# A change to a kernel

A Trainium2 kernel in raw Bass. Each change is traced through the code before it is run; then its result is given, and at the end why.

## The inputs

From the reference program:

~~~python
D_MODEL = 1024
BATCH = 1
SEQ = 256
DEPTH = 2
DEC_BATCH = 8
DEC_SEQ = 4
PAST_LEN = 1024
PAGE_SIZE = 128
N_EVEN = (DEPTH + 1) // 2
N_ODD = DEPTH // 2
D_FF = 2816
EPS = 1e-6
H_A = 8
DH_A = 64
H_IDX = 16
D_IDX = 64
TOPK_MAX = 256
IDX_Q_BLOCK = 64
H_B = 8
DH_B = 64
R_DECAY = 64
R_AAA = 64
R_GATE = 128
D_B_IN = 3 * H_B * DH_B + R_DECAY + R_AAA + R_GATE
LNX_EPS = 64e-5
H_C = 4
DK_C = 64
DV_C = 128
ROPE_BASE = 10000.0
H_D = 4
DK_D = 64
DV_D = 128
CONV_W = 4
CHUNK = 64
D_AB_IN = 3 * H_A * DH_A + H_IDX * D_IDX + D_IDX + H_IDX + D_B_IN
D_AB_OUT = H_A * DH_A + H_B * DH_B
D_CD_IN = 2 * H_C * DK_C + 2 * H_C * DV_C + 2 * H_D * DK_D + 2 * H_D * DV_D + 2 * H_D
D_CD_OUT = H_C * DV_C + H_D * DV_D
kernel_name = 'hybrid_dsa_rwkv7_retnet_mlstm_step'
F32 = jnp.float32
~~~

The reference program's inputs, by name, type and shape:

~~~text
x_prompt: float32 [1, 256, 1024]
x_sample: float32 [8, 4, 1024]
cache_k: float32 [1, 80, 128, 8, 64]
cache_v: float32 [1, 80, 128, 8, 64]
cache_kidx: float32 [1, 80, 128, 64]
state_rwkv: float32 [1, 8, 8, 64, 64]
state_shift: float32 [1, 8, 1792]
state_ret: float32 [1, 8, 4, 64, 128]
state_mlstm_C: float32 [1, 8, 4, 128, 64]
state_mlstm_n: float32 [1, 8, 4, 64]
state_mlstm_m: float32 [1, 8, 4]
state_conv: float32 [1, 8, 3, 512]
page_table: int32 [8, 8]
norm_g: float32 [2, 6, 1024]
ffn_wg: float32 [2, 2, 1024, 2816]
ffn_wu: float32 [2, 2, 1024, 2816]
ffn_wd: float32 [2, 2, 2816, 1024]
ab_w_in: float32 [1, 1024, 4432]
ab_w_out: float32 [1, 1024, 1024]
kidx_g: float32 [1, 64]
rwkv_mu: float32 [1, 1792]
rwkv_w0: float32 [1, 512]
rwkv_w2: float32 [1, 64, 512]
rwkv_a0: float32 [1, 512]
rwkv_a2: float32 [1, 64, 512]
rwkv_g2: float32 [1, 128, 512]
rwkv_kk: float32 [1, 512]
rwkv_ka: float32 [1, 512]
rwkv_rk: float32 [1, 8, 64]
rwkv_lnx_g: float32 [1, 512]
rwkv_lnx_b: float32 [1, 512]
cd_w_in: float32 [1, 1024, 3080]
cd_w_out: float32 [1, 1024, 1024]
ret_gn: float32 [1, 4, 128]
conv_w: float32 [1, 4, 512]
conv_b: float32 [1, 512]
mlstm_if_b: float32 [1, 2, 4]
mlstm_gn: float32 [1, 4, 128]
~~~

## The kernel

This version passes the check below. Parts that the changes do not touch are left out, as marked.

~~~python
from collections import namedtuple
from contextlib import ExitStack
import numpy as np
import concourse.bass as bass
from concourse import mybir
F32 = mybir.dt.float32
I32 = mybir.dt.int32
ALU = mybir.AluOpType
ACT = mybir.ActivationFunctionType
AX_X = mybir.AxisListType.X
P = 128
D_MODEL, D_FF = 1024, 2816
KT = D_MODEL // P
FT = D_FF // P
TP = 256
NB, TS = 8, 4
NS = NB * TS
NT = TP + NS
# ... lines 19 to 27 left out
        self.nc, self.ctx, self.ins, self.outs = nc, ctx, ins, outs
# ... lines 29 to 35 left out
        self.stores = 0
# ... lines 37 to 61 left out
        self.stored = sem("stored")
# ... lines 63 to 142 left out
def split_pair(c, dve, first, u, i=0):
# ... lines 144 to 232 left out
class Tail:
# ... lines 234 to 264 left out
    def act(self, act, bank):
        c = self.c
        f2 = 1.0 / (self.factor * self.factor)
        act.wait_ge(c.post_sum, self.done + 1)
        act.activation(self.sd[:, :], bank[:, 0:QT], ACT.Sqrt, scale=f2 / D_MODEL,
                       bias=c.eps[:, 0:1] if f2 == 1 else c.eps[:, 1:2]).then_inc(c.post_sd, 1)
# ... lines 271 to 277 left out
    def dve(self, dve):
# ... lines 279 to 286 left out
        def scaled(n0, n1):
            r = c.banks[1][:, 0:NT].rearrange("p (a t) -> p a t", a=1).to_broadcast([P, n1 - n0, NT])
            c.links["dve"] += 1
            dve.tensor_tensor(self.t[:, n0:n1], self.yg[:, n0:n1], r, ALU.mult).then_inc(c.chain["dve"], 1)
# ... lines 291 to 378 left out
    first, first_down = c.pairs, c.downs
# ... lines 380 to 537 left out
        for half in range(2):
# ... lines 539 to 574 left out
def project_values(c, pe, pair, tile_done, tiles=(0, 1, 2), ks=range(KT)):
    pe.wait_ge(c.pair_split, pair + 2)
    for i in tiles:
        t0, n = TOK[i]
        for k in ks:
            cols = slice(t0, t0 + n)
# ... lines 581 to 590 left out
CH = 5
L = 64
NP_ = CH * L
# ... lines 594 to 601 stand in the diff
    S = {}
    for n in ("mix_loaded", "rows_loaded", "par_loaded", "state_loaded", "shift_ready", "mixed", "lora_in", "lora_sum", "lora_out", "ld_done", "w_done",
              "kk_sq", "kk_sum", "kk_max", "root_done", "inverse_done", "kk_all", "ar_done", "bk_done", "prod_done", "sv_done",
# ... lines 605 to 607 left out
        S[n] = c.stage_sem(n + "_rk")
    mu = par[:, 0:14]
    w0, a0, kkw, ka, rk, lng, lnb, omka = (par[:, 14 + 4 * j:18 + 4 * j] for j in range(8))
    wa2 = idx.cmask[:, :, :].rearrange("p a n -> p (a n)")
    shiftT = idx.shared_cols[:, 0:14 * NB].rearrange("p (j b) -> p j b", b=NB)
    seg = c.rstd
# ... lines 614 to 621 stand in the diff
    AR = spare[:, 2 * HP * NP_:4 * HP * NP_].rearrange("p (a h n) -> p a h n", a=2, h=HP)
    BK = spare[:, 0:2 * HP * NP_].rearrange("p (h c a l) -> p h c a l", h=HP, c=CH, a=2)
    BKt = spare[:, 4 * HP * NP_:4 * HP * NP_ + CH * HP * P].rearrange("p (c h n) -> p c h n", c=CH, h=HP)
    G = c.down[:, :].rearrange("p s k m -> p (s k m)")[:, 0:CH * 2 * HP * P].rearrange("p (c q h n) -> p c q h n", c=CH, q=2, h=HP)
    MATS = CH * HP * L
# ... lines 627 to 633 stand in the diff
    pair_rows = spare[0:8, MATS:MATS + HP * P].rearrange("p (h n) -> p h n", h=HP)
    I0 = spare[:, MATS + HP * P:MATS + HP * P + 2 * HP * L].rearrange("p (h a n) -> p h a n", h=HP, a=2)[:, :, :, 0:NS]
    gmask = spare[:, 2048:2048 + 2 * P].rearrange("p (a n) -> p a n", a=2)
    av, Gt = ymix[:, 4:8], c.xscratch2[:, HP:2 * HP]
    spare = c.xscratch2[:, :].rearrange("p k t -> p (k t)")
    RHS, STt, RS = (spare[:, o:o + HP * L].rearrange("p (h l) -> p h l", h=HP) for o in (0, HP * L, 2 * HP * L))
    spare = pages[:, :].rearrange("p j n -> p (j n)")
    s0t = z[:, Z_R:Z_V].rearrange("p a t -> p (a t)")[:, 0:NB * HP * L].rearrange("p (b h l) -> p b h l", b=NB, h=HP)
# ... lines 642 to 648 stand in the diff
        return slice(q * 64, q * 64 + 64)
    def bc(ap, shape):
        return ap.to_broadcast(shape)
    def first_loads(pool):
        pool.wait_ge(A["wi_done"], 1)
        pool.wait_ge(A["ip_rel"], 16)
        for dst, src in ((par[:, 0:14 + 7 * HP], "rk_par"), (shiftT, "shiftT"), (seg[:, :], "seg"), (pair_cols, "pair_cols"), (bmask, "bmask"),
                         (id2, "id2"), (amask, "amask"), (gmask, "gmask")):
            pool.dma_start(dst, c.ins[src]).then_inc(S["mix_loaded"], 16)
    def lora_loads(pool):
        pool.wait_ge(A["mp_done"], 1)
        pool.dma_start(wa2, c.ins["wa2"]).then_inc(S["mix_loaded"], 16)
    def zeros(pool):
        pool.wait_ge(A["kv_used"], NB + 3)
        pool.memset(AR[:, :, :, NT:NP_], 0.0).then_inc(S["zeroed"], 1)
        pool.memset(BK[:, :, 4, :, NS:L], 0.0).then_inc(S["zeroed"], 1)
        pool.wait_ge(A["kv_used"], NB + 4)
        pool.memset(U[:, :, :, :, :], 0.0).then_inc(S["zeroed"], 1)
    def restricted_keys(pool):
        pool.wait_ge(S["x_out"], N_POWERS)
        for h in range(HP):
            pool.tensor_tensor(BKb[:, h], BKt[:, 4, h].rearrange("p (a n) -> p a n", a=1).to_broadcast([P, NB, P]),
                               bmask.rearrange("p (b a) -> p b a", a=1).to_broadcast([P, NB, P]), ALU.mult).then_inc(S["ub_done"], 1)
    def sample_decays(pool):
        for h in range(HP):
# ... lines 674 to 685 stand in the diff
        sp.wait_ge(S["shift_ready"], 1)
        sp.dma_start(c.outs["shift"], zlast[:, :, :]).then_inc(out.slot_free, 16)
        sp.wait_ge(S["dve_grp"], 15)
        send_pairs(c, sp, c.ins["w_ab_out"], 0, 1)
        sp.wait_ge(S["st_out"], 4)
        c.store(sp, c.outs["rwkv_p"], ST[:, 1])
        sp.wait_ge(S["y_sum"], 5)
        sp.wait_ge(S["ub_done"], HP)
# ... lines 694 to 715 stand in the diff
        ln(dve.tensor_scalar(e1, e1, -EXP_HALF, None, ALU.mult))
# ... lines 717 to 749 stand in the diff
    def chunks(dve, ln):
# ... lines 751 to 771 left out
        for it in range(1, 6):
# ... lines 773 to 796 left out
                dve.tensor_tensor(ST[:, 0], ps, wc, ALU.mult).then_inc(S["st_out"], 1)
# ... lines 798 to 800 left out
                dve.tensor_tensor(ST[:, c_ % 2], STt[:, :, :], wc, ALU.mult).then_inc(S["st_out"], 1)
# ... lines 802 to 841 left out
        dve.reciprocal(rows8, rows8).then_inc(S["inverse_done"], 1)
        sample_state(2)
        split_pair(c, dve, out.first, 1)
        for h in range(HP):
            dve.wait_ge(S["var_all"], h + 1)
            dve.tensor_tensor(f3[:, h], f3[:, h], B[2 + h % 2][:, 0:NT], ALU.mult).then_inc(S["var_used"], 1)
            dve.wait_ge(S["var_used"], h + 1)
            dve.tensor_tensor(ymix[:, 4 + h], f3[:, h], f1[:, h], ALU.add).then_inc(out.ymix_made, 1)
# ... lines 850 to 852 left out
        sample_state(3)
# ... lines 854 to 881 stand in the diff
            act.activation(Gt[:, h], free[h][:, 0:NT], ACT.Copy).then_inc(S["lora_out"], 1)
        act.wait_ge(S["zeroed"], 3)
# ... lines 884 to 897 left out
        for it in range(1, 6):
            src, dst = (it - 1) % 2, it % 2
# ... lines 900 to 934 left out
        for h in range(HP):
            act.wait_ge(S["yc_done"], h + 1)
            act.activation(f2[:, h], e2[:, h], ACT.Square).then_inc(S["yc_sq"], 1)
        act.wait_ge(S["i0_sum"], 2)
        act.activation(rows8, B[6][0:8, 0:NT], ACT.Sqrt, scale=1.0 / 64, bias=c.eps[0:8, 3:4]).then_inc(S["root_done"], 1)
        act.wait_ge(S["var_all"], HP)
        for h in range(HP):
            act.wait_ge(out.ymix_made, 2 + h)
# ... lines 943 to 952 stand in the diff
            mm = pe.matmul(B[1][0:8, 0:NT], pair_cols[:, h], f2[:, h], start=(h == 0), stop=(h == HP - 1))
        mm.then_inc(S["kk_sum"], 1)
# ... lines 955 to 974 stand in the diff
                pe.wait_ge(S["act_out"], c_ - 2)
# ... lines 976 to 981 left out
    def chunk_products(pe):
        pe.wait_ge(S["bk_done"], 1)
# ... lines 984 to 1022 left out
        for it in range(1, 6):
            src, dst = (it - 1) % 2, it % 2
# ... lines 1025 to 1148 left out
        def spread(h):
            if h >= 2:
                pe.wait_ge(S["var_used"], h - 1)
            pe.matmul(B[2 + h % 2][:, 0:NT], pair_rows[:, h], rows8, start=True, stop=True).then_inc(S["var_all"], 1)
# ... lines 1153 to 1161 left out
                out.product(pe, n, k_)
        for k_ in range(4, KT):
# ... lines 1164 to 1171 stand in the diff
N_POWERS = 1 + len(GROUPS[0]) + 4 * len(GROUPS[1])
NEG = -1.0e30
TAKEN = -3.0e38
KP = 64
KS = 256
# ... lines 1177 to 1183 stand in the diff
class IndexKeys:
    def __init__(self, c, ctx):
        self.table = c.sb("table", [1, NB * NPG], I32, ctx=ctx)
        self.keys = c.sb("index_keys", [P, NB, PAST], ctx=ctx)
        self.table_loaded, self.landed = c.stage_sem("table_loaded"), c.stage_sem("index_keys_landed")
        self.par_loaded = c.stage_sem("par_loaded_ds")
# ... lines 1190 to 1196 left out
        self.numbers = {}
    def read_numbers(self, sp, c, *sequences):
        for b in sequences:
            self.numbers[b] = [sp.value_load(self.table[0:1, bass.ds(b * NPG + j, 1)], min_val=0, max_val=c.n_pool - 1) for j in range(NPG)]
def dsa_stage(c, z, vtok, ymix, ymix_lo, idx, pre, joined):
    nc = c.nc
    npairs, stream, first = 16, c.ins["w_ab"], c.pairs
    assert first % RING == 2
    z_done, v_sum, rt_ready, v_done = (
        c.stage_sem(n + "_ab") for n in ("z_done", "v_sum", "rt_ready", "v_done"))
    c.limit = nc.sbuf_top
    S = {n: c.stage_sem(n + "_ds") for n in (
        "ki_sq", "ki_sum", "ki_sd", "ki_done", "wi_done", "qi_done", "qz_zero", "qz_done",
        "ip_sum", "ip_rel", "ip_acc", "is_sum", "is_rel", "is_used", "is_out",
        "tp_max", "tp_rep", "mp_done", "q_moved", "ts_max", "ts_rep", "ms_done",
        "sp_sum", "ri_done", "nb_done", "sp_exp", "pn_done", "pt_sum", "pt_out", "op_sum", "op_out",
        "ks_sum", "ks_out", "mb_sum", "mb_done", "ss_nb", "ss_exp", "ss_norm", "st_sum", "st_out", "pv_sum", "pv_out", "kv_used")}
    kv_landed = [c.stage_sem(f"kv_landed{i}") for i in range(6)]
    S["par_loaded"] = idx.par_loaded
    with ExitStack() as ctx:
# ... lines 1217 to 1224 left out
        shared = sb("shared", [P, 160 + 1536 + 16 + 2 * KEYS])
        early = ymix[:, 0:4].rearrange("p a t -> p (a t)")
# ... lines 1227 to 1229 left out
        qz = shared[:, 672:1696].rearrange("p (b h n) -> p b h n", b=NB, h=HP)
        iss, rank = (shared[0:NS, 1712 + i * KEYS:1712 + (i + 1) * KEYS] for i in range(2))
        zlast = sb("zlast", [P, 14, 1 + NB])
        spare = c.down[:, :].rearrange("p s k m -> p (s k m)")
# ... lines 1234 to 1257 left out
        rk = recurrence(c, z, ymix, ymix_lo, idx, S, par, zlast, shared, eight_pages, two_pages, joined)
        KEY_SLOTS = (0, 1, 2, 3, 0, 1, 2, 3)
        KEY_LOADS = (1, 1, 1, 1, 2, 2, 2, 2)
        VALUE_SLOTS = (4, 5, 0, 1, 2, 3, 4, 5)
        VALUE_LOADS = (1, 1, 3, 3, 3, 3, 2, 2)
# ... lines 1263 to 1268 left out
        B = c.banks
        q, k, qz_src, ki = z[:, 0:4], z[:, 4:8], z[:, 8:16], z[:, 30]
        def half(u):
            return slice(u * 64, u * 64 + 64)
        def quarter(s):
            return slice(s * NS, s * NS + NS)
        def sync(sp):
            def load(src, b, slot, js=range(NPG)):
                for j in js:
                    sp.dma_start(page_of(slot, j),
                                 c.ins[src][bass.ds(idx.numbers[b][j], 1)].rearrange("a p n -> (a p) n")).then_inc(kv_landed[slot], 16)
            def load_halves(src, b, slots_of, used):
                for u in range(2):
                    sp.wait_ge(S["kv_used"], used - 1 + u)
                    for e in range(2):
                        load(src, b + e, slots_of[b + e], range(4 * u, 4 * u + 4))
            send_pair_loop(c, sp, stream, RING, 3)
            send_pairs(c, sp, stream, 16, 2)
            for dst, src in ((idx.kidg[:, :], "kidg"), (idx.cmask[:, :, :], "cmask"), (idx.nmask[:, :], "nmask"), (idx.nmask32[:, :], "nmask32"),
                             (idx.esel[:, :], "esel"), (idx.wmask[:, :, :], "wmask"), (idx.bsel[:, :, :], "bsel")):
                sp.dma_start(dst, c.ins[src]).then_inc(idx.par_loaded, 16)
            sp.wait_ge(idx.table_loaded, 16)
            idx.read_numbers(sp, c, 0, 1, 2, 3)
            sp.wait_ge(c.pair_done, first + npairs)
# ... lines 1293 to 1311 stand in the diff
                    load("cache_k", b, KEY_SLOTS[b], range(4 * u, 4 * u + 4))
            for u in range(2):
                sp.wait_ge(S["kv_used"], 6 + 2 * u)
# ... lines 1315 to 1318 left out
            sp.wait_ge(c.stored, 48)
# ... lines 1320 to 1324 left out
        def gpsimd(pool):
            pool.wait_ge(z_done, 1)
            pool.memset(qi[:, :, :, :, :], 0.0).then_inc(S["qz_zero"], 1)
            pool.wait_ge(c.pair_done, first + npairs + 2)
            pool.wait_ge(S["qz_zero"], 1)
            pool.memset(qz[:, :, :, :], 0.0).then_inc(S["qz_zero"], 1)
            rk.first_loads(pool)
            pool.wait_ge(S["is_out"], 2)
            for s in range(4):
# ... lines 1334 to 1339 stand in the diff
        def tensor(pe):
            def values_in(i, ks):
                project_values(c, pe, first + npairs, lambda i, mm: mm.then_inc(*((v_sum, 1) if i < 2 else (c.pair_done, 2))), (i,), ks)
            def index_scores(i):
                if i >= 2:
                    pe.wait_ge(S["ip_rel"], 2 * i - 2)
                for e in range(2):
                    for t in range(2):
                        p_ = (i + t) % 2
# ... lines 1349 to 1357 left out
            pe.wait_ge(S["par_loaded"], 112)
# ... lines 1359 to 1363 left out
            pe.wait_ge(S["wi_done"], 1)
            index_scores(0)
            for n in range(KT):
# ... lines 1367 to 1373 stand in the diff
            def weigh(n):
                g, ch = n // 3, n % 3
                c0, w = CHUNKS[ch]
# ... lines 1377 to 1381 left out
                else:
                    for s in range(4):
# ... lines 1384 to 1390 stand in the diff
                if ch == 0:
                    pe.wait_ge(idx.landed, 16 * NB * NPG)
                if n >= 3:
                    pe.wait_ge(S["is_rel"], n - 2)
                for e in range(2):
                    b = 2 * g + e
                    rhs = kix[:, b, c0:c0 + w] if ch < 2 else ki[:, TP:NT]
                    mm = pe.matmul(B[2 + n % 3][64 * e:64 * e + 64, 0:w], qi[:, b].rearrange("p a h t -> p (a h t)"), rhs, start=True, stop=True)
                mm.then_inc(S["is_sum"], 1)
# ... lines 1400 to 1406 stand in the diff
                    pe.wait_ge(S["pt_out"], h - 1)
# ... lines 1408 to 1411 left out
            def values(h):
                hp, p_ = h // 2, h % 2
# ... lines 1414 to 1459 left out
            pe.wait_ge(S["ms_done"], 1)
            pe.wait_ge(S["ks_out"], 6)
            for n in range(6):
                g, ch = n // 3, n % 3
                c0, w = CHUNKS[ch]
# ... lines 1465 to 1470 stand in the diff
                for m in range(3):
                    n = 3 * g + m
                    if n >= 3:
                        pe.wait_ge(S["st_out"], n - 2)
# ... lines 1475 to 1483 left out
            def sample_values(seqs, js):
                g = seqs[0] // 4
                for j in js:
                    for b in seqs:
                        cols = slice(32 * (b % 4), 32 * (b % 4) + 32)
                        if j < NPG:
                            mm = pe.matmul(B[5 + g][cols, :], pts[:, g, j, cols], page_of(VALUE_SLOTS[b], j), start=(j == 0), stop=False)
                        else:
                            mm = pe.matmul(B[5 + g][cols, :], pts[0:NS, g, 8, cols], vtok[0:NS, 2, :], start=False, stop=True)
                return mm
            def pages_landed(seqs):
                for b in seqs:
# ... lines 1496 to 1517 stand in the diff
            rk.chunk_products(pe)
# ... lines 1519 to 1523 left out
        def scalar(act):
            pre.act_sd(act, B[6])
            act.wait_ge(z_done, 1)
            act.dma_start(idx.table[:, :], c.ins["table"]).then_inc(idx.table_loaded, 16)
            act.wait_ge(idx.table_loaded, 16)
# ... lines 1529 to 1533 left out
            def value_rows(i):
                n = TOK[i][1]
                if i < 2:
                    act.wait_ge(v_sum, i + 2)
                else:
                    act.wait_ge(c.pair_done, first + npairs + 2)
                act.activation(vtok[0:n, i], B[4 + i][0:n, :], ACT.Copy, scale=rt[0:n, i:i + 1]).then_inc(v_done, 1)
# ... lines 1541 to 1547 left out
            act.activation(kisd[:, :], B[0][:, 0:NT], ACT.Sqrt, scale=1.0 / 64, bias=c.eps[:, 0:1]).then_inc(S["ki_sd"], 1)
            for n in range(16):
# ... lines 1550 to 1552 left out
                act.activation(rel4[:, n % 4], B[n % 4][:, :], ACT.Relu).then_inc(S["ip_rel"], 1)
# ... lines 1554 to 1560 stand in the diff
                act.wait_ge(S["is_sum"], n + 1)
# ... lines 1562 to 1567 stand in the diff
                    act.activation(sc[:, g, c0:c0 + w], B[5 + ch][:, 0:w], ACT.Copy).then_inc(S["ks_out"], 1)
# ... lines 1569 to 1584 left out
                    keys_out(0)
# ... lines 1586 to 1591 stand in the diff
            def weights_out(g):
                for m in range(3):
                    act.wait_ge(S["st_sum"], 3 * g + m + 1)
                    if m < 2:
                        act.activation(pts[:, g, 4 * m:4 * m + 4], B[m][:, :].rearrange("p (j r) -> p j r", j=4), ACT.Copy).then_inc(S["st_out"], 1)
                    else:
                        act.activation(pts[0:NS, g, 8], B[m][0:NS, 0:P], ACT.Copy).then_inc(S["st_out"], 1)
            def values_out(g):
# ... lines 1600 to 1608 stand in the diff
            rk.chunks_out(act)
        def vector(dve):
            def ln(ins):
                c.link(dve, "dve", ins)
            project_dve(c, dve, z, z_done, npairs, npairs + 2, first, pre)
            dve.wait_ge(S["par_loaded"], 112)
# ... lines 1615 to 1648 left out
                    dve.match_replace(out=work[:, t], in_to_replace=t8[:, t], in_values=work[:, t], imm_value=TAKEN).then_inc(S["tp_rep"], 1)
# ... lines 1650 to 1661 stand in the diff
                ln(dve.tensor_reduce(mx[:, bf], B[bf][:, :].rearrange("p (t n) -> p t n", t=2), AX_X, ALU.max))
                dve.tensor_scalar(nb_[:, bf], mx[:, bf], -SCALE_A, None, ALU.mult).then_inc(S["nb_done"], 1)
# ... lines 1664 to 1667 left out
            def out(hp):
                dve.wait_ge(S["op_sum"], 2 * hp + 2)
                dve.tensor_copy(ymix[:, hp, 0:TP], B[4][:, 0:TP]).then_inc(S["op_out"], 1)
            dve.wait_ge(S["is_used"], 12)
# ... lines 1672 to 1676 left out
            def top_eight(i):
                if i:
                    dve.wait_ge(S["ts_rep"], i)
                dve.max(sq[:, 8 * i:8 * i + 8], wq).then_inc(S["ts_max"], 1)
                if i < QW // 8 - 1:
                    dve.wait_ge(S["ts_max"], i + 1)
                    dve.match_replace(out=wq, in_to_replace=sq[:, 8 * i:8 * i + 8], in_values=wq, imm_value=TAKEN).then_inc(S["ts_rep"], 1)
            def merge_quarters():
# ... lines 1685 to 1691 left out
                while d >= 1:
                    av, bv = (x.rearrange("p (m e d) -> p m e d", e=2, d=d) for x in (a, b))
                    dve.tensor_tensor(bv[0:96, :, 0], av[0:96, :, 0], av[0:96, :, 1], ALU.max)
                    last = dve.tensor_tensor(bv[0:96, :, 1], av[0:96, :, 0], av[0:96, :, 1], ALU.min)
                    if d == 1:
                        last.then_inc(S["ts_max"], 1)
                    else:
# ... lines 1699 to 1705 stand in the diff
                ln(dve.scalar_tensor_tensor(pb_[quarter(0)], moved[quarter(0)], -1.0, pa_[quarter(0)], ALU.mult, ALU.max))
                ln(dve.tensor_reduce(kth[:, :], pb_[quarter(0)], AX_X, ALU.min))
# ... lines 1708 to 1720 stand in the diff
                    if i == ROUNDS[h] + 1:
                        norm(h)
                if ROUNDS[h] == ROUNDS[h + 1]:
# ... lines 1724 to 1730 left out
            def masked(g):
                for ch, (c0, w) in enumerate(CHUNKS):
                    n = 3 * g + ch
                    dve.wait_ge(S["ks_out"], n + 1)
                    dve.wait_ge(S["mb_sum"], n + 1)
                    dve.tensor_tensor(sc[:, g, c0:c0 + w], sc[:, g, c0:c0 + w], B[6 + n % 2][:, 0:w], ALU.add).then_inc(S["mb_done"], 1)
            def largest(g):
                dve.wait_ge(S["mb_done"], 3 * g + 3)
                ln(dve.tensor_reduce(mxs[:, g:g + 1], sc[:, g], AX_X, ALU.max))
                dve.tensor_scalar(nbs[:, g:g + 1], mxs[:, g:g + 1], -SCALE_A, None, ALU.mult).then_inc(S["ss_nb"], 1)
            def divided(g):
                dve.wait_ge(S["ss_exp"], g + 1)
# ... lines 1743 to 1752 stand in the diff
                dve.wait_ge(S["pv_sum"], g + 1)
                for h in range(8):
                    src = B[6 * g][half(h % 2), (h // 2) * P:(h // 2) * P + P].rearrange("p (b h t) -> p b h t", b=4, h=8)
                    last = dve.tensor_copy(ymix[half(h % 2), h // 2, TP + 16 * g:TP + 16 * g + 16].rearrange("p (b t) -> p b t", t=TS), src[:, :, h])
# ... lines 1757 to 1763 left out
class CdParams:
    def __init__(self, c, ctx):
        def sb(n, shape, src=None):
# ... lines 1767 to 1787 left out
    def load(self, c, eng):
        for t, src in self.loads:
            eng.dma_start(t[:], c.ins[src]).then_inc(self.loaded, 16)
def cd_stage(c, z, vtok, ymix, ymix_lo, params, pre, out):
    npairs, stream, first = 8, c.ins["w_cd"], c.pairs
    assert first % RING == 0
    z_done, v_sum, rt_sum, rt_ready, v_done, gates_raw = (
        c.sem(n + "_cd") for n in ("z_done", "v_sum", "rt_sum", "rt_ready", "v_done", "gates_raw"))
    GATES, VC, VD, OUT = npairs, npairs + 1, npairs + 3, npairs + 5
    ymix_made, ymix_high, ymix_split = out.ymix_made, out.ymix_high, out.ymix_split
    states_stored, wt_made = out.slot_free, c.sem("wt_made_cd")
    S = {n: c.sem(n + "_cm") for n in (
        "n_loaded", "rs_loaded", "c_loaded", "rot_sum", "rope_done", "qdec_done", "ext_pad", "conv_out", "conv_done", "silu_done",
        "gate_x", "gate_ln", "gate_arg", "gate_exp", "s_sum", "s_out", "kt_sum", "kt_out", "y_sum", "y_out", "rp_sum", "rp_out",
        "vb_done", "rn_sum", "rn_out", "gut_sum", "m_sum", "e_arg", "e_exp", "qk_sum", "a_done", "emj_sum", "emj_out", "sq_sum", "qsc_done",
        "wt_sum", "c_kept", "kd_sum", "kd_out", "num_sum", "h_done", "cp_sum", "cp_out", "kb_done", "cn_sum", "cn_out", "n_sum", "n_out",
        "mean_sum", "yc_done", "yc_sq", "var_sum", "var_sd", "var_rows", "var_all", "var_used", "gates_done", "padded")}
    with ExitStack() as ctx:
# ... lines 1806 to 1808 left out
        p_ = params
# ... lines 1810 to 1812 left out
        spare = c.ring[:, :].rearrange("p s a k m -> p (s a k m)")
        c0 = c.in_pair_hi("c0_cm", [P, NB, 4, 64], 0)[:, :, :, :]
# ... lines 1815 to 1851 left out
        B = c.banks
        vc, vd = vtok[:, 0:3], vtok[:, 3:6]
        Q, K, GC, OG = z[:, 0:2], z[:, 2:4], z[:, 4:8], z[:, 12:16]
        def half(u):
            return slice(u * 64, u * 64 + 64)
# ... lines 1857 to 1860 left out
        def sync(sp):
# ... lines 1862 to 1869 left out
            def out_pair(u):
                slot = (first + OUT + u) % RING
# ... lines 1872 to 1911 left out
            def ln(ins):
                c.link(dve, "dve", ins)
# ... lines 1914 to 2113 left out
        def scalar(act):
            def value_rows(w, i):
                n = TOK[i][1]
                if i < 2:
                    act.wait_ge(v_sum, 2 * w + i + 1)
                else:
                    act.wait_ge(c.pair_done, first + (VC, VD)[w] + 2)
                act.activation(vtok[0:n, 3 * w + i], B[4 + i][0:n, :], ACT.Copy, scale=rt[0:n, i:i + 1]).then_inc(v_done, 1)
# ... lines 2122 to 2394 left out
        self.c, self.name, self.first, self.ymix_lo, self.banks = c, name, first, ymix_lo, banks
# ... lines 2396 to 2416 left out
    first = c.pairs
# ... lines 2418 to 2537 left out
    cols = np.concatenate([q, k, qi, zb, ki, ki, wi, np.zeros((D_MODEL, 112), np.float32)], 1)
# ... lines 2539 to 2606 left out
    last = np.concatenate([TP - 1 - np.arange(TP), np.tile(TS - 1 - np.arange(TS), P // TS)]).reshape(3, P).T
# ... lines 2608 to 2636 left out
    pair = (np.arange(8)[:, None, None] == 2 * np.arange(4)[:, None] + q[None]).astype(np.float32)
# ... lines 2638 to 2676 left out
    ins = {name: nc.dram_tensor(f"in_{name}", a.shape, _mybir.dt.from_np(a.dtype), kind="ExternalInput").ap()
           for name, a in laid.items()}
# ... lines 2679 to 2683 left out
~~~

## The check

Each version is built for the chip and then run in the instruction-level simulator with its race detector on. The run must end, and the outputs must be finite and agree with the reference within bounds. A version can fail by a data race, a semaphore race, a deadlock, NaN or inf, wrong values, a read of memory that it has not written, or a refusal by the build. The simulator fills memory that was never written with NaN and refuses most reads of bytes that still belong to an earlier tile.

## Change 1, to the kernel above

~~~diff
--- before.py
+++ after.py
@@ -594,8 +594,9 @@
 HP = 4
 Z_R, Z_K, Z_V, Z_WA, Z_G = 16, 20, 24, 28, 29
 EXP_HALF = float(np.exp(-0.5))
+MIXED = 27
 Recurrence = namedtuple("Recurrence", (
-    "first_loads", "lora_loads", "zeros", "restricted_keys", "sample_decays", "rows_load", "last_loads", "stores", "inputs", "chunks", "lora_inputs", "lora_out", "decays", "chunks_out",
+    "first_loads", "lora_loads", "zeros", "restricted_keys", "sample_decays", "mixing", "last_tokens", "rates_taken", "rows_load", "last_loads", "stores", "inputs", "chunks", "decay_inputs", "lora_out", "decays", "chunks_out",
     "decay_products", "key_squares", "rate_products", "key_norms", "value_products", "chunk_products"))
 def recurrence(c, z, ymix, ymix_lo, idx, A, par, zlast, shared, pages, small, out):
     nc = c.nc
@@ -614,8 +615,9 @@
     spare = idx.wmask[:, :, :].rearrange("p a n -> p (a n)")
     pair_cols, bmask = spare[:, 0:8 * HP].rearrange("p (h n) -> p h n", h=HP), spare[:, 8 * HP:8 * HP + NB]
     id2, amask = z[:, 31, 0:L], z[:, 31, L:3 * L].rearrange("p (a n) -> p a n", a=2)
-    D, lw = z[:, 0:14], z[:, 14:16]
-    e1, e2, e3 = D[:, 0:4], D[:, 4:8], D[:, 8:12]
+    lw = z[:, 14:16]
+    e1, e2, e3 = z[:, 0:4], z[:, 4:8], z[:, 8:12]
+    decay_in, gate_in = z[0:64, Z_WA], z[:, Z_G]
     f1, f2, f3 = (shared[:, i * HP * NT:(i + 1) * HP * NT].rearrange("p (h t) -> p h t", h=HP) for i in range(3))
     rows8 = shared[0:8, 3 * HP * NT:3 * HP * NT + NT]
     spare = c.ring[:, :].rearrange("p s a k m -> p (s a k m)")
@@ -627,7 +629,7 @@
     spare = idx.keys[:, :].rearrange("p b n -> p (b n)")
     PW, PWT = ([spare[:, o:o + MATS].rearrange("p (m l) -> p m l", l=L) for o in os] for os in ((0, MATS), (2 * MATS, 3 * MATS)))
     U = spare[:, 4 * MATS:6 * MATS].rearrange("p (c q h l) -> p c q h l", c=CH, q=2, h=HP)
-    g2 = spare[:, 6 * MATS:6 * MATS + 512]
+    g2 = z[:, 12:14].rearrange("p a t -> p (a t)")[:, 0:512]
     BKb = spare[:, 0:HP * NB * P].rearrange("p (h b n) -> p h b n", h=HP, b=NB)
     spare = c.xscratch[:, :].rearrange("p k t -> p (k t)")
     X = spare[:, 0:MATS].rearrange("p (n l) -> p n l", l=L)
@@ -642,7 +644,7 @@
     AKV = spare[:, NB * HP * L:NB * HP * L + MATS].rearrange("p (c h l) -> p c h l", c=CH, h=HP)
     ST = small[:, 0:2 * HP * L].rearrange("p (a h l) -> p a h l", a=2, h=HP)
     B = c.banks
-    free = [B[2], B[3], B[4], B[7]]
+    free, early = [B[2], B[3], B[4], B[7]], [B[3], B[4], B[6], B[7]]
     r, k, v = z[:, Z_R:Z_R + 4], z[:, Z_K:Z_K + 4], z[:, Z_V:Z_V + 4]
     yT = f3
     def half(q):
@@ -674,12 +676,42 @@
             pool.wait_ge(S["ss_add"], h + 1)
             pool.tensor_tensor(s0t[:, :, h], s0t[:, :, h], bc(e1[:, h, TP + TS - 1:NT:TS].rearrange("p (b a) -> p b a", a=1), [P, NB, L]),
                                ALU.mult).then_inc(S["ss_out"], 1)
+    def mixing(pool):
+        pool.wait_ge(S["mix_loaded"], 16 * 9)
+        pool.wait_ge(S["shift_ready"], 1)
+        zz = z[:, 16:30]
+        n = 0
+        def step(out_, in0, in1, op):
+            nonlocal n
+            if n:
+                pool.wait_ge(S["mixed"], n)
+            pool.tensor_tensor(out_, in0, in1, op).then_inc(S["mixed"], 1)
+            n += 1
+        def rates(j0, j1, w):
+            return mu[:, j0:j1].rearrange("p (j a) -> p j a", a=1).to_broadcast([P, j1 - j0, w])
+        d = shared[:, 0:2 * (TP - 1)].rearrange("p (j t) -> p j t", j=2)
+        for j in range(0, 14, 2):
+            pair = zz[:, j:j + 2]
+            step(d, pair[:, :, 0:TP - 1], pair[:, :, 1:TP], ALU.subtract)
+            step(d, d, rates(j, j + 2, TP - 1), ALU.mult)
+            step(pair[:, :, 1:TP], pair[:, :, 1:TP], d, ALU.add)
+        first = shared[:, 0:14].rearrange("p (j a) -> p j a", a=1)
+        step(first, zz[:, :, 0:1], rates(0, 14, 1), ALU.mult)
+        step(zz[:, :, 0:1], zz[:, :, 0:1], first, ALU.subtract)
+        ds = shared[:, 0:14 * NS].rearrange("p (j n) -> p j n", j=14)
+        d4 = shared[:, 0:14 * NS].rearrange("p (j b t) -> p j b t", j=14, t=TS)
+        zs = zz[:, :, TP:NT].rearrange("p a (b t) -> p a b t", t=TS)
+        step(d4[:, :, :, 1:TS], zs[:, :, :, 0:TS - 1], zs[:, :, :, 1:TS], ALU.subtract)
+        step(d4[:, :, :, 0], shiftT[:, :, :], zs[:, :, :, 0], ALU.subtract)
+        step(ds, ds, rates(0, 14, NS), ALU.mult)
+        step(zz[:, :, TP:NT], zz[:, :, TP:NT], ds, ALU.add)
+        assert n == MIXED
     def rows_load(sp):
         sp.wait_ge(A["op_sum"], 8)
         sp.dma_start(pair_rows, c.ins["pair_rows"]).then_inc(S["rows_loaded"], 16)
+        sp.wait_ge(A["ms_done"], 1)
+        sp.dma_start(g2, c.ins["g2"]).then_inc(S["par_loaded"], 16)
     def last_loads(sp):
-        sp.wait_ge(A["kv_used"], NB + 4)
-        sp.dma_start(g2, c.ins["g2"]).then_inc(S["par_loaded"], 16)
         sp.wait_ge(S["prod_done"], HP)
         sp.dma_start(s0t, c.ins["s0t"]).then_inc(S["state_loaded"], 16)
     def stores(sp):
@@ -694,22 +726,14 @@
         send_pairs(c, sp, c.ins["w_ab_out"], 1, 3)
         sp.wait_ge(S["ss_out"], HP)
         c.store(sp, c.outs["rwkv_s"], s0t[:, :, :, :])
-    def inputs(dve, ln):
-        dve.wait_ge(S["mix_loaded"], 16 * 9)
-        dve.wait_ge(c.stored, 48)
+    def last_tokens(dve):
         zz = z[:, 16:30]
         dve.tensor_copy(zlast[:, :, 0:1], zz[:, :, TP - 1:TP])
-        ln(dve.tensor_copy(zlast[:, :, 1:1 + NB], zz[:, :, TP + TS - 1:NT:TS]))
-        dve.tensor_scalar(omka, ka, -1.0, 1.0, ALU.mult, ALU.add)
-        dve.tensor_tensor(D[:, :, 1:TP], zz[:, :, 0:TP - 1], zz[:, :, 1:TP], ALU.subtract).then_inc(S["shift_ready"], 1)
-        dve.tensor_scalar(D[:, :, 0:1], zz[:, :, 0:1], -1.0, None, ALU.mult)
-        Ds = D[:, :, TP:NT].rearrange("p a (b t) -> p a b t", t=TS)
-        zs = zz[:, :, TP:NT].rearrange("p a (b t) -> p a b t", t=TS)
-        dve.tensor_tensor(Ds[:, :, :, 1:TS], zs[:, :, :, 0:TS - 1], zs[:, :, :, 1:TS], ALU.subtract)
-        ln(dve.tensor_tensor(Ds[:, :, :, 0], shiftT[:, :, :], zs[:, :, :, 0], ALU.subtract))
-        for j in [12, 13, 4, 5, 6, 7, 0, 1, 2, 3, 8, 9, 10, 11]:
-            ins = dve.scalar_tensor_tensor(zz[:, j], D[:, j], mu[:, j:j + 1], zz[:, j], ALU.mult, ALU.add).then_inc(S["mixed"], 1)
-        dve.wait_ge(S["mixed"], 14)
+        dve.tensor_copy(zlast[:, :, 1:1 + NB], zz[:, :, TP + TS - 1:NT:TS]).then_inc(S["shift_ready"], 1)
+    def inputs(dve, ln):
+        dve.wait_ge(S["mixed"], MIXED)
+        dve.wait_ge(c.stored, 48)
+        ln(dve.tensor_scalar(omka, ka, -1.0, 1.0, ALU.mult, ALU.add))
         for h in range(HP):
             dve.tensor_scalar(f1[:, h], k[:, h], kkw[:, h:h + 1], None, ALU.mult).then_inc(S["kk_sq"], 1)
         dve.wait_ge(S["lora_out"], HP)
@@ -717,33 +741,35 @@
         for h in range(HP):
             last = dve.tensor_tensor_scan(e2[:, h], seg[:, :], e1[:, h], 0.0, ALU.mult, ALU.add)
         ln(last)
+        dve.tensor_tensor(e3, e2, e1, ALU.subtract).then_inc(S["kk_max"], 1)
+        dve.wait_ge(S["lora_out"], 2 * HP)
+        for h in range(HP):
+            last = dve.tensor_scalar(f3[:, h], av[:, h], ka[:, h:h + 1], omka[:, h:h + 1], ALU.mult, ALU.add)
+        ln(last)
+        ln(dve.tensor_tensor(k, k, f3[:, :, :], ALU.mult))
         dve.wait_ge(S["kk_sum"], 1)
         dve.tensor_scalar(rows8, B[1][0:8, 0:NT], 1e-24, None, ALU.max).then_inc(S["kk_max"], 1)
-        dve.tensor_tensor(e3, e2, e1, ALU.subtract).then_inc(S["kk_max"], 1)
+        def scaled(slot_of, a):
+            for q in range(2):
+                for c0, c1, n in ((0, 4, L), (4, 5, NS)):
+                    cols = slice(c0 * L, c0 * L + (c1 - c0) * n)
+                    last = dve.tensor_tensor(BK[half(q), :, c0:c1, slot_of(q), 0:n],
+                                             a[half(q), :, cols].rearrange("p h (c l) -> p h c l", l=n),
+                                             e2[half(q), :, cols].rearrange("p h (c l) -> p h c l", l=n), ALU.mult)
+            return last
+        dve.wait_ge(S["w_done"], 3)
+        dve.wait_ge(S["zeroed"], 2)
+        dve.tensor_tensor(AR[:, 1, :, 0:NT], r, e1, ALU.mult)
+        scaled(lambda q: 1 - q, k)
         dve.wait_ge(S["root_done"], 1)
         dve.reciprocal(rows8, rows8).then_inc(S["inverse_done"], 1)
         for h in range(HP):
             dve.wait_ge(S["kk_all"], h + 1)
             last = dve.tensor_tensor(f1[:, h], f1[:, h], free[h][:, 0:NT], ALU.mult)
         ln(last)
-        dve.wait_ge(S["lora_out"], 2 * HP)
-        dve.tensor_tensor(f2[:, :, :], f1[:, :, :], av[:, :, :], ALU.mult)
-        for h in range(HP):
-            last = dve.tensor_scalar(f3[:, h], av[:, h], ka[:, h:h + 1], omka[:, h:h + 1], ALU.mult, ALU.add)
-        ln(last)
-        ln(dve.tensor_tensor(k, k, f3[:, :, :], ALU.mult))
-        dve.wait_ge(S["w_done"], 3)
-        dve.wait_ge(S["zeroed"], 2)
-        dve.scalar_tensor_tensor(AR[:, 0, :, 0:NT], f1[:, :, :], -1.0, e3, ALU.mult, ALU.mult)
-        dve.tensor_tensor(AR[:, 1, :, 0:NT], r, e1, ALU.mult).then_inc(S["ar_done"], 1)
-        for q in range(2):
-            for slot, a in ((q, f2), (1 - q, k)):
-                for c0, c1, n in ((0, 4, L), (4, 5, NS)):
-                    cols = slice(c0 * L, c0 * L + (c1 - c0) * n)
-                    last = dve.tensor_tensor(BK[half(q), :, c0:c1, slot, 0:n],
-                                             a[half(q), :, cols].rearrange("p h (c l) -> p h c l", l=n),
-                                             e2[half(q), :, cols].rearrange("p h (c l) -> p h c l", l=n), ALU.mult)
-        last.then_inc(S["bk_done"], 1)
+        dve.scalar_tensor_tensor(AR[:, 0, :, 0:NT], f1[:, :, :], -1.0, e3, ALU.mult, ALU.mult).then_inc(S["ar_done"], 1)
+        ln(dve.tensor_tensor(f2[:, :, :], f1[:, :, :], av[:, :, :], ALU.mult))
+        scaled(lambda q: q, f2).then_inc(S["bk_done"], 1)
         dve.wait_ge(S["bk_done"], 1)
         for h in range(HP):
             dve.scalar_tensor_tensor(e2[:, h], r[:, h], rk[:, h:h + 1], k[:, h], ALU.mult, ALU.mult).then_inc(S["prod_done"], 1)
@@ -854,28 +880,27 @@
         dve.wait_ge(out.slot_free, 16)
         split_pair(c, dve, out.first, 2)
         split_pair(c, dve, out.first, 3)
-    def lora_inputs(act):
-        act.wait_ge(S["mixed"], 2)
-        act.activation(lw[0:64, 0], z[0:64, Z_WA], ACT.Tanh).then_inc(S["lora_in"], 1)
-        act.activation(lw[:, 1], z[:, Z_G], ACT.Sigmoid).then_inc(S["lora_in"], 1)
+    def decay_inputs(act):
+        act.wait_ge(S["mixed"], MIXED)
+        act.activation(decay_in, decay_in, ACT.Tanh).then_inc(S["lora_in"], 1)
     def lora_out(act):
-        act.wait_ge(S["mixed"], 14)
+        act.activation(gate_in, gate_in, ACT.Sigmoid).then_inc(S["lora_in"], 1)
         for h in range(HP):
             act.wait_ge(S["lora_sum"], h + 1)
-            act.activation(e1[:, h], free[h][:, 0:NT], ACT.Sigmoid, bias=w0[:, h:h + 1]).then_inc(S["lora_out"], 1)
+            act.activation(e1[:, h], early[h][:, 0:NT], ACT.Sigmoid, bias=w0[:, h:h + 1]).then_inc(S["lora_out"], 1)
+        for h in range(HP):
+            act.wait_ge(S["lora_sum"], HP + h + 1)
+            act.activation(av[:, h], early[h][:, 0:NT], ACT.Sigmoid, bias=a0[:, h:h + 1]).then_inc(S["lora_out"], 1)
+    def decays(act):
         act.wait_ge(S["kk_sq"], HP)
         act.activation(f2[:, :, :], f1[:, :, :], ACT.Square).then_inc(S["ld_done"], 1)
-        for h in range(HP):
-            act.wait_ge(S["lora_sum"], HP + h + 1)
-            act.activation(av[:, h], free[h][:, 0:NT], ACT.Sigmoid, bias=a0[:, h:h + 1]).then_inc(S["lora_out"], 1)
         act.wait_ge(S["kk_max"], 1)
-        act.activation(rows8, rows8, ACT.Sqrt).then_inc(S["root_done"], 1)
-    def decays(act):
-        act.wait_ge(S["kk_max"], 2)
         act.activation(e3, e3, ACT.Exp).then_inc(S["w_done"], 1)
         act.activation(e1, e2, ACT.Exp).then_inc(S["w_done"], 1)
         act.wait_ge(S["w_done"], 2)
         act.activation(e2, e2, ACT.Exp, scale=-1.0).then_inc(S["w_done"], 1)
+        act.wait_ge(S["kk_max"], 2)
+        act.activation(rows8, rows8, ACT.Sqrt).then_inc(S["root_done"], 1)
     def chunks_out(act):
         for h in range(HP):
             act.wait_ge(S["lora_sum"], 2 * HP + h + 1)
@@ -943,10 +968,11 @@
             act_mask(act, c.xhi[:, 4 + h], ymix[:, 4 + h]).then_inc(out.ymix_high, 1)
     def decay_products(pe):
         pe.wait_ge(S["mix_loaded"], 16 * 9)
-        pe.wait_ge(A["st_out"], 6)
-        pe.wait_ge(S["lora_in"], 2)
+        pe.wait_ge(S["lora_in"], 1)
+        pe.wait_ge(A["mb_done"], 6)
+        pe.wait_ge(A["op_out"], 4)
         for h in range(HP):
-            pe.matmul(free[h][:, 0:NT], wa2[0:64, h * P:h * P + P], lw[0:64, 0], start=True, stop=True).then_inc(S["lora_sum"], 1)
+            pe.matmul(early[h][:, 0:NT], wa2[0:64, h * P:h * P + P], decay_in, start=True, stop=True).then_inc(S["lora_sum"], 1)
     def key_squares(pe):
         pe.wait_ge(S["ld_done"], 1)
         for h in range(HP):
@@ -955,20 +981,22 @@
     def rate_products(pe):
         for h in range(HP):
             pe.wait_ge(S["lora_out"], h + 1)
-            pe.matmul(free[h][:, 0:NT], wa2[64:128, h * P:h * P + P], z[64:128, Z_WA], start=True, stop=True).then_inc(S["lora_sum"], 1)
+            pe.matmul(early[h][:, 0:NT], wa2[64:128, h * P:h * P + P], z[64:128, Z_WA], start=True, stop=True).then_inc(S["lora_sum"], 1)
     def key_norms(pe):
-        pe.wait_ge(S["lora_out"], 2 * HP)
         pe.wait_ge(S["rows_loaded"], 16)
         pe.wait_ge(S["inverse_done"], 1)
         for h in range(HP):
             pe.matmul(free[h][:, 0:NT], pair_rows[:, h], rows8, start=True, stop=True).then_inc(S["kk_all"], 1)
+    def rates_taken(pe):
+        pe.wait_ge(S["lora_out"], 2 * HP)
     def value_products(pe):
+        pe.wait_ge(S["lora_in"], 2)
         pe.wait_ge(S["par_loaded"], 16)
         pe.wait_ge(S["ar_done"], 1)
         for h in range(HP):
-            pe.matmul(free[h][:, 0:NT], g2[:, h * P:h * P + P], lw[:, 1], start=True, stop=True).then_inc(S["lora_sum"], 1)
+            pe.matmul(free[h][:, 0:NT], g2[:, h * P:h * P + P], gate_in, start=True, stop=True).then_inc(S["lora_sum"], 1)
         pe.wait_ge(S["lora_out"], 3 * HP)
-        pe.wait_ge(S["mixed"], 14)
+        pe.wait_ge(S["mixed"], MIXED)
         for c_ in range(CH):
             n = L if c_ < 4 else NS
             if c_ >= 3:
@@ -1164,8 +1192,8 @@
             for n in range(4):
                 out.product(pe, n, k_)
         pe.wait_ge(S["ss_add"], HP)
-    return Recurrence(first_loads=first_loads, lora_loads=lora_loads, zeros=zeros, restricted_keys=restricted_keys, sample_decays=sample_decays, rows_load=rows_load, last_loads=last_loads, stores=stores,
-                      inputs=inputs, chunks=chunks, lora_inputs=lora_inputs, lora_out=lora_out, decays=decays, chunks_out=chunks_out,
+    return Recurrence(first_loads=first_loads, lora_loads=lora_loads, zeros=zeros, restricted_keys=restricted_keys, sample_decays=sample_decays, mixing=mixing, last_tokens=last_tokens, rates_taken=rates_taken, rows_load=rows_load, last_loads=last_loads, stores=stores,
+                      inputs=inputs, chunks=chunks, decay_inputs=decay_inputs, lora_out=lora_out, decays=decays, chunks_out=chunks_out,
                       decay_products=decay_products, key_squares=key_squares, rate_products=rate_products, key_norms=key_norms, value_products=value_products,
                       chunk_products=chunk_products)
 GROUPS = (((0, 8), (8, 16), (16, 20)), ((0, 8), (8, 16)))
@@ -1177,7 +1205,7 @@
 PAST = 1024
 NPG = 8
 QW = KS + 8
-ROUNDS = (0, 3, 14, 17, 28, 31, 33, 33, 33)
+ROUNDS = (6, 10, 14, 23, 27, 31, 33, 33, 33)
 KEYS = PAST + NS
 CHUNKS = ((0, 512), (512, 512), (PAST, NS))
 SCALE_A = 64 ** -0.5
@@ -1293,19 +1321,19 @@
             load("cache_k", 0, KEY_SLOTS[0])
             load("cache_v", 1, VALUE_SLOTS[1])
             idx.read_numbers(sp, c, 4, 5)
+            for u in range(4):
+                sp.wait_ge(S["is_sum"], 3 * u + 2)
+                load("cache_k", 2 + u // 2, KEY_SLOTS[2 + u // 2], range(4 * (u % 2), 4 * (u % 2) + 4))
+            sp.wait_ge(S["is_used"], 12)
             sp.wait_ge(c.pair_done, first + npairs + 2)
             load("cache_k", 1, KEY_SLOTS[1])
+            load("cache_v", 0, VALUE_SLOTS[0])
+            idx.read_numbers(sp, c, 6)
+            idx.read_numbers(sp, c, 7)
             sp.wait_ge(v_done, 3)
             c.store(sp, c.outs["v_p"], vtok[:, 0:2])
             c.store(sp, c.outs["v_s"], vtok[0:NS, 2])
             c.store(sp, c.outs["k"], z[:, 4:8])
-            for u in range(4):
-                sp.wait_ge(S["is_sum"], 3 * u + 2)
-                load("cache_k", 2 + u // 2, KEY_SLOTS[2 + u // 2], range(4 * (u % 2), 4 * (u % 2) + 4))
-            sp.wait_ge(S["is_used"], 12)
-            load("cache_v", 0, VALUE_SLOTS[0])
-            idx.read_numbers(sp, c, 6)
-            idx.read_numbers(sp, c, 7)
             for u in range(2):
                 sp.wait_ge(S["kv_used"], 2 + 2 * u)
                 for b in range(4, 8):
@@ -1334,6 +1362,7 @@
                 pool.dma_start(iss[:, s * KS:(s + 1) * KS], iq[quarter(s), 0:KS]).then_inc(S["q_moved"], 16)
                 pool.dma_start(iss[:, PAST + s * 8:PAST + s * 8 + 8], iq[quarter(s), KS:QW]).then_inc(S["q_moved"], 16)
             rk.lora_loads(pool)
+            rk.mixing(pool)
             rk.zeros(pool)
             rk.restricted_keys(pool)
             rk.sample_decays(pool)
@@ -1367,7 +1396,6 @@
                 values_in(1, range(n, n + 1))
                 if n < 7:
                     index_scores(n + 1)
-            values_in(2, range(KT))
             pe.wait_ge(S["qi_done"], 1)
             pe.wait_ge(S["wi_done"], 1)
             pe.wait_ge(S["ip_rel"], 16)
@@ -1384,7 +1412,7 @@
                         mm = pe.matmul(B[5][quarter(s), KS:QW], wsel[:, g], rel[:, n % 3, 8 * s:8 * s + 8],
                                        start=False, stop=(g == 3), skip_group_check=True)
                 mm.then_inc(S["is_used"], 1)
-            pe.wait_ge(v_done, 3)
+            pe.wait_ge(v_done, 2)
             for n in range(12):
                 g, ch = n // 3, n % 3
                 c0, w = CHUNKS[ch]
@@ -1400,7 +1428,7 @@
                 if n >= 1:
                     weigh(n - 1)
             weigh(11)
-            pe.wait_ge(S["wi_done"], 1)
+            values_in(2, range(KT))
             def probs_out(h):
                 pe.wait_ge(S["pn_done"], h + 1)
                 if h >= 2:
@@ -1465,6 +1493,7 @@
                 if n >= 2:
                     pe.wait_ge(S["mb_done"], n - 1)
                 pe.matmul(B[6 + n % 2][:, 0:w], bsel[:, g], iss[:, c0:c0 + w], start=True, stop=True).then_inc(S["mb_sum"], 1)
+            rk.decay_products(pe)
             pe.wait_ge(S["pt_out"], 8)
             def weights_transposed(g):
                 pe.wait_ge(S["ss_norm"], g + 1)
@@ -1496,22 +1525,23 @@
                     pe.wait_ge(kv_landed[VALUE_SLOTS[b]], 128 * VALUE_LOADS[b])
             weights_transposed(0)
             pe.wait_ge(S["st_out"], 3)
+            pe.wait_ge(v_done, 3)
             pages_landed(range(4))
             sample_values(range(4), range(4)).then_inc(S["kv_used"], 1)
+            rk.rate_products(pe)
             weights_transposed(1)
             sample_values(range(4), range(4, NPG + 1)).then_inc(S["kv_used"], 2)
-            rk.decay_products(pe)
+            rk.key_squares(pe)
             pe.wait_ge(S["st_out"], 6)
+            rk.rates_taken(pe)
             pages_landed((4, 5))
-            sample_values((4, 5), range(3))
-            rk.key_squares(pe)
-            sample_values((4, 5), range(3, 6))
-            rk.rate_products(pe)
-            sample_values((4, 5), range(6, NPG + 1)).then_inc(S["kv_used"], 1)
-            pages_landed((6, 7))
-            sample_values((6, 7), range(2))
-            rk.key_norms(pe)
-            sample_values((6, 7), range(2, NPG + 1)).then_inc(S["kv_used"], 1)
+            for u in range(2):
+                for b in (6, 7):
+                    pe.wait_ge(kv_landed[VALUE_SLOTS[b]], 128 * (VALUE_LOADS[b] - 1) + 64 * (u + 1))
+                if u == 0:
+                    sample_values(range(4, 8), range(4))
+                    rk.key_norms(pe)
+            sample_values(range(4, 8), range(4, NPG + 1)).then_inc(S["kv_used"], 2)
             rk.value_products(pe)
             heads_transposed(0)
             heads_transposed(1)
@@ -1554,7 +1584,6 @@
                 if n == 3:
                     value_rows(0)
             value_rows(1)
-            value_rows(2)
             act.wait_ge(S["ip_acc"], 32)
             for n in range(12):
                 w = CHUNKS[n % 3][1]
@@ -1562,6 +1591,7 @@
                 if n >= 3:
                     act.wait_ge(S["is_used"], n - 2)
                 act.activation(rel[:, n % 3, 0:w], B[2 + n % 3][:, 0:w], ACT.Relu).then_inc(S["is_rel"], 1)
+            value_rows(2)
             def keys_out(g):
                 for ch, (c0, w) in enumerate(CHUNKS):
                     act.wait_ge(S["ks_sum"], 4 * g + 4)
@@ -1586,6 +1616,7 @@
             norm(7)
             pt_out(act, 7)
             keys_out(1)
+            rk.decay_inputs(act)
             for g in range(2):
                 act.wait_ge(S["ss_nb"], g + 1)
                 act.activation(sc[:, g], sc[:, g], ACT.Exp, scale=SCALE_A, bias=nbs[:, g:g + 1], accum_out=rss[:, g:g + 1]).then_inc(S["ss_exp"], 1)
@@ -1600,9 +1631,8 @@
                 act.wait_ge(S["kv_used"], NB + 2 * g + 3)
                 act.activation(pa_flat[:, g], B[5 + g][:, :], ACT.Copy).then_inc(S["pv_out"], 1)
             weights_out(0)
+            rk.lora_out(act)
             weights_out(1)
-            rk.lora_inputs(act)
-            rk.lora_out(act)
             rk.decays(act)
             values_out(0)
             values_out(1)
@@ -1650,12 +1680,14 @@
             dve.wait_ge(S["tp_rep"], n)
             ln(dve.tensor_scalar(work[:, :, :], work[:, :, :], -2.0e38, NEG, ALU.is_gt, ALU.mult))
             dve.tensor_tensor(mp[:, :, :], work[:, :, :], cmask[:, :, :], ALU.add).then_inc(S["mp_done"], 1)
-            dve.wait_ge(S["qz_zero"], 2)
-            for h in range(HP):
-                for p_ in range(2):
-                    last = dve.tensor_copy(qz[half(p_), :, h, (2 * h + p_) * TS:(2 * h + p_) * TS + TS],
-                                           q[half(p_), h, TP:NT].rearrange("p (b t) -> p b t", t=TS))
-            last.then_inc(S["qz_done"], 1)
+            def sample_queries():
+                dve.wait_ge(S["qz_zero"], 2)
+                rk.last_tokens(dve)
+                for h in range(HP):
+                    for p_ in range(2):
+                        last = dve.tensor_copy(qz[half(p_), :, h, (2 * h + p_) * TS:(2 * h + p_) * TS + TS],
+                                               q[half(p_), h, TP:NT].rearrange("p (b t) -> p b t", t=TS))
+                last.then_inc(S["qz_done"], 1)
             def head(h):
                 bf = h % 2
                 dve.wait_ge(S["sp_sum"], h + 1)
@@ -1699,7 +1731,7 @@
                         ln(last)
                     a, b = b, a
                     d //= 2
-            def select():
+            def threshold():
                 dve.wait_ge(S["ts_max"], QW // 8 + 1)
                 ln(dve.tensor_copy(moved[quarter(0)], pa_[quarter(2)]))
                 dve.wait_ge(S["q_moved"], 128)
@@ -1708,13 +1740,19 @@
                 ln(dve.tensor_scalar(above, iss[:, :], kth[:, 0:1], None, ALU.is_gt))
                 dve.tensor_reduce(n_above[:, :], above, AX_X, ALU.add)
                 ln(dve.tensor_scalar(iss[:, :], iss[:, :], kth[:, 0:1], None, ALU.is_equal))
+            def select():
                 dve.tensor_scalar(n_equal[:, :], n_above[:, :], -1.0, float(KS), ALU.mult, ALU.add)
                 ln(dve.tensor_tensor_scan(rank[:, :], c.ones[0:NS, 0:1].to_broadcast([NS, KEYS]), iss[:, :], 0.0, ALU.mult, ALU.add))
                 ln(dve.scalar_tensor_tensor(rank[:, :], rank[:, :], n_equal[:, 0:1], iss[:, :], ALU.is_le, ALU.mult))
                 ln(dve.tensor_tensor(rank[:, :], rank[:, :], above, ALU.add))
                 ln(dve.tensor_scalar(iss[:, :], rank[:, :], -NEG, NEG, ALU.mult, ALU.add))
                 dve.tensor_tensor(iss[:, PAST:KEYS], iss[:, PAST:KEYS], nmask32[:, :], ALU.add).then_inc(S["ms_done"], 1)
+            for i in range(ROUNDS[0]):
+                top_eight(i)
+            sample_queries()
             for h in range(8):
+                if h == 7:
+                    threshold()
                 head(h)
                 for i in range(ROUNDS[h], ROUNDS[h + 1]):
                     top_eight(i)
@@ -1743,10 +1781,10 @@
                 ln(dve.reciprocal(ris[:, g:g + 1], rss[:, g:g + 1]))
                 dve.tensor_scalar(sc[:, g], sc[:, g], ris[:, g:g + 1], None, ALU.mult).then_inc(S["ss_norm"], 1)
             masked(0)
+            masked(1)
             largest(0)
-            masked(1)
+            largest(1)
             divided(0)
-            largest(1)
             divided(1)
             rk.inputs(dve, ln)
             for g in range(2):
~~~

### Trace

1. Hunks in order.
- Names: `MIXED = 27`; `e1,e2,e3` become z[0:4], z[4:8], z[8:12]; `decay_in`, `gate_in` lie in z[28], z[29]; `g2` moves from `idx.keys` to z[12:14]; `early` = B3,B4,B6,B7.
- Token mixing moves from DVE to Pool (`shared[:, 0:510]` as scratch). `last_tokens` gives `shift_ready`. The `g2` load waits `ms_done`.
- `inputs` is reordered. ACT gets `decay_inputs`, `lora_out`, `decays`; PE gets `early` banks and `rates_taken`.
- `ROUNDS` changes. SP loads are reordered. `values_in(2)` and `value_rows(2)` move after index scoring.
- `decay_products` moves ahead of `weights_transposed`. Values of 4..7 merge, with half waits on `kv_landed`.
- `select` splits; `sample_queries` follows six rounds; `masked(1)` moves forward.

2. Mixing count. Seven pairs of three steps give 21; two for the first token give 23; four for samples give 27. This equals `MIXED`. First trip: j=0, d=[P,2,255] from unmixed columns, times mu, added to 1:256. Last: j=12, z[28:30]. Token 0 becomes z-mu*z, as `D[:, :, 0:1]` gave. Samples: 14*32=448 columns, with t=0 taken from `shiftT`. Each step waits for the preceding count, so RAW on Pool is ordered. Operands are SBUF tensors, legal on Pool.

3. Do Pool's inputs arrive? `mix_loaded` needs 144: eight loads in `first_loads` plus `wa2` make nine. `shift_ready` follows the second `zlast` copy on DVE, so the old last tokens are saved before mixing. DVE waits `qz_zero` 2, which Pool gives earlier. No cycle here.

4. Does scratch 0:510 collide? `qz` starts at 672, `iss` at 1712, so neither is touched. The other tenant of 0:672 is `f1`. `f1` is written after `mixed` 27.

5. z reuse. `e1` overwrites q: ACT waits `lora_sum`, given by PE after its score products, and the DVE copies of q precede `qz_done`. `e2` overwrites k: DVE waits `c.stored` 48. `g2` overwrites z[12:14] inside `qz_src`, where `sq`, `moved` and `pa_` also lie: their last use on DVE comes before `ms_done`. Width 2*288=576 holds 512. The in-place Tanh touches partitions 0:64, while rate products read 64:128. `value_products` waits `lora_in` 2 for the sigmoid.

6. Banks. `decay_products` waits `mb_done` 6 (B6,B7) and `op_out` 4 (B4). B3's exact last user is partly unseen, but `op_out` 4 needs `op_sum` 8. `rate_products` waits each `lora_out` h+1 before rewriting the bank. `sample_values` for g=1 writes B6 only after `rates_taken` waits `lora_out` 8. `key_squares` writes B1 before PE's wait on `st_out` 6; `ld_done` comes from ACT after `weights_out(1)` in its FIFO, so B1 has been copied. `key_norms` uses B2,B3,B4,B7: `st_out` 6 and `lora_out` 8 were waited.

7. Value rows. B4 and B5 are covered by `v_done` 2. B6 for i=2 is read by ACT before the head work; `v_done` 3 is waited before `sample_values`. The exact first key sum into B6 is in left-out lines.

8. SP order. Slots 2 and 3 now load before `pair_done`. They wait `is_sum` 2,5,8,11, each freeing two sequences of `kix`: 2*1024 columns, exactly four pages of 512. That fits slots laid in `idx.keys`, whose old index reads are finished. Slot 1 and slot 4 keep `pair_done` and `is_used` waits before them.

9. Rounds. Six before heads, then 4,4,9,4,4,2,0,0, total 33. Each of heads 0..5 has at least two trips, so `norm` at `ROUNDS[h] + 1` still occurs: h=5 gives i=32. `threshold` at h=7 waits `ts_max` 34; the merge call is left out but belongs to h=5, after the last of the 33 rounds.

10. Deadlock search. ACT: `weights_out(0)`, `lora_out`, `weights_out(1)`, `decays`. PE: transpose 0, values first half, `rate_products`, transpose 1, second half, `key_squares`. Transpose 1 can finish without ACT's second copy. `decays` needs `kk_sq`, issued before DVE's `lora_out` wait. DVE needs `zeroed` 2, from `kv_used` 11, reached before `key_squares`. `key_norms` needs `inverse_done`, reached through `kk_sum` 1. It closes. `kv_used` goes 9, 11, 13; the waits for 12 and 13 are still met.

11. Half waits: for b=6, slot 4, `VALUE_LOADS` 2: u=0 waits 128+64=192; u=1 waits 256. Eight page DMAs of +16 each fill 128..256. Which increments can meet 192? `load_halves` issues js 0..3 after one `kv_used` value and js 4..7 after the next: `sp.wait_ge(S["kv_used"], used - 1 + u)`. Nothing printed makes the second half wait for landing of the first. These slots held V0 and V1, which PE frees with +1 and then +2; both come before PE reaches the 192 wait.

12. So eight DMAs on `kv_landed[4]` can be in flight at that wait. The Trainium skill's DMA page says completion is not FIFO per issuing engine, and increments of a later DMA's engines can fill an earlier count. E.g. pages 0..3 give 60 and page 4 gives 4: 192 is reached while page 3 is partly absent. PE then runs `sample_values(range(4, 8), range(4))`, reading pages 0..3. Slot 5 for b=7 is the same. The preceding code used full counts here (256), which are unambiguous. The exact call for b 6,7 is in a left-out line, but the half counts only make sense with it.

13. Weighing: the rest of the rearrangement closes on printed lines. The 192 wait can be met by different increments on ordinary schedules. The likely first failure is a semaphore race at that wait; the remaining doubt is whether the detector takes one SP queue's DMAs as ordered.

Verdict before the run: it fails with a semaphore race (chance of passing: 49 in 100).

### Result

The version failed with a semaphore race.

~~~text
SemaphoreRace: SP (I-1246) increments semaphore 203:kv_landed4 from 192 to 208 and is not ordered after PE (I-3396)'s wait for it >= 192, which can be met by SP (I-1237) (incremented it to 144), SP (I-1238) (incremented it to 160), SP (I-1239) (incremented it to 176), SP (I-1240) (incremented it to 192) and also by SP (I-1238) (incremented it to 160), SP (I-1239) (incremented it to 176), SP (I-1240) (incremented it to 192) and this update: on hardware the wait may pass after either.
~~~

## Trying a fix

Steps 11 and 12 of the trace found this. SP's increment 192 to 208 of `kv_landed4` is a page DMA of the second half; the PE wait for 192 is the `u == 0` pass for b=6. Slot 5, b=7, has the same slip. Only 256 counts every page.

~~~diff
--- before.py
+++ after.py
@@ -1536,10 +1536,7 @@
             rk.rates_taken(pe)
             pages_landed((4, 5))
-            for u in range(2):
-                for b in (6, 7):
-                    pe.wait_ge(kv_landed[VALUE_SLOTS[b]], 128 * (VALUE_LOADS[b] - 1) + 64 * (u + 1))
-                if u == 0:
-                    sample_values(range(4, 8), range(4))
-                    rk.key_norms(pe)
+            pages_landed((6, 7))
+            sample_values(range(4, 8), range(4))
+            rk.key_norms(pe)
             sample_values(range(4, 8), range(4, NPG + 1)).then_inc(S["kv_used"], 2)
             rk.value_products(pe)
~~~

With both slots waited at 256, no increment of the load is left that could stand in for another. The loads depend on `kv_used` values given before this point, and the earlier version waited for 256 before `key_norms` too, so a new deadlock is unlikely. The merged products and all moves stay. The doubt is a second fault behind the first, such as the mixing scratch in `shared`. Chance of passing: 71 in 100.

The patched version passed the check.

The run confirms that waiting for 256 on both slots closes the race; the patched version was not run on a chip. It cures the fault and mends slot 5 too. It gives up the half waits: the first-half products and `key_norms` now wait for all pages. So "all moves stay" is too wide. The forecast's `kv_used` order rests on a left-out `load_halves` call. No second fault showed.

## Why change 1 failed

The deciding rule is in the Trainium skill's DMA page: engines finish independently, so two DMAs in flight on one semaphore can fill each other's count, with stale data observed on trn2. With the second half's DMAs in flight beside the first half's, a count of 192 does not name the pages that landed. Before the change, `pages_landed((6, 7))` asked for the full count, which no subset of the DMAs could supply. On hardware the products could read a page that has not fully landed (not run).

The trace in hindsight. Steps 11 and 12 decided it, and they hold. Step 12's sum recounts as 128 + 60 + 4 = 192.

The result settles step 13's doubt for this case: at this wait the detector does not take the increments of `kv_landed4` by one SP queue's DMAs as ordered. It also bears out step 12's reading of the left-out `load_halves` call, since a later SP increment raises the same semaphore past 192.

Step 8's placing of the page slots in `idx.keys`, step 6's last user of B3 and step 9's merge call rested on left-out lines. The patched version keeps those parts and passes, which says nothing about a chip.

To carry over. When a change splits a full DMA-count wait into partial counts, check whether later DMAs on the same semaphore are ordered after that wait, or after the landing of the DMAs that it counts. Either order is enough. If neither holds, add one of them, wait for the full total of all that can be in flight, or give each part its own semaphore and wait for that part's full total.
